# A change to a kernel

A Trainium2 kernel in raw Bass. Each change is traced through the code before it is run; then its result is given, and at the end why.

## The inputs

From the reference program:

~~~python
D_MODEL = 2048
BATCH = 1
SEQ = 256
DEPTH = 1
POOL_WINDOWS = (2, 4, 8, 16)
POOL_GROUPS = 4
POOL_GROUP_DIM = D_MODEL // 16
POOL_WIDTH = POOL_GROUPS * POOL_GROUP_DIM
GDN_HEAD_DIM = 128
GDN_HEADS = (3 * D_MODEL // 8) // GDN_HEAD_DIM
GDN_WIDTH = GDN_HEADS * GDN_HEAD_DIM
GDN_CONV = 4
GDN_CHUNK = 64
LRU_BLOCK_DIM = 128
LRU_WIDTH = D_MODEL - POOL_WIDTH - GDN_WIDTH
LRU_BLOCKS = LRU_WIDTH // LRU_BLOCK_DIM
LRU_CONV = 4
LRU_C = 8.0
IN_SIZES = (POOL_WIDTH, GDN_WIDTH, GDN_WIDTH, GDN_WIDTH, GDN_WIDTH, GDN_HEADS, GDN_HEADS, LRU_WIDTH, LRU_WIDTH)
IN_COLS = POOL_WIDTH + 4 * GDN_WIDTH + 2 * GDN_HEADS + 2 * LRU_WIDTH
D_FF = 3 * D_MODEL
FFN_CONV = 3
EPS = 1e-6
DEPTH_2 = 2
CHUNK = 64
Q_BLOCK = 128
N_BRANCH = 3
BRANCH_WIDTH = D_MODEL // 2
A_NOPE = 128
A_ROPE = 64
A_V = 128
A_HEADS = BRANCH_WIDTH // A_V
A_Q_RANK = D_MODEL // 4
A_KV_RANK = D_MODEL // 8
A_ROPE_THETA = 10000.0
B_DK = 64
B_DV = 128
B_HEADS = BRANCH_WIDTH // B_DV
B_ROT = B_DK // 4
def setup_inputs(seed=0):
    out = dict(first_inputs(seed))
    for name, value in second_inputs(seed + 1).items():
        if name != "x":
            out[name + "_2"] = value
    return out
def setup_inputs(seed=0):
    import zlib
    import numpy as np
    out = dict(_drawn_inputs(seed))
    spreads = {}
    factors = {'norm1_w': 3.225,
     'pool_b': 8.0,
     'gdn_norm_w': 5.776,
     'lru_conv_b': 2.809,
     'lru_ba': 8.0,
     'lru_bx': 8.0,
     'norm2_w': 3.378,
     'g_pre_2': 4.1,
     'a_g_cq_2': 8.0,
     'a_g_ckv_2': 8.0,
     'a_g_q_2': 8.0,
     'a_g_k_2': 8.0,
     'b_g_q_2': 8.0,
     'b_g_k_2': 8.0,
     'b_g_sub_2': 8.0,
     'c_g_q_2': 8.0,
     'c_g_k_2': 8.0,
     'c_rel_bias_2': 4.687}
    for name, (base, spread) in spreads.items():
        noise = np.random.default_rng([zlib.crc32(name.encode()), seed]).standard_normal(out[name].shape)
        drawn = base * np.exp(spread * noise) if base else spread * noise
        out[name] = jnp.asarray(drawn.astype(out[name].dtype))
    for name, factor in factors.items():
        out[name] = (out[name] * factor).astype(out[name].dtype)
    return out
~~~

## The kernel

This version passes the check below. Parts that the changes do not touch are left out, as marked.

~~~python
from contextlib import ExitStack
import concourse.bass as bass
import numpy as np
from concourse import mybir
F32 = mybir.dt.float32
F32R = mybir.dt.float32r
ALU = mybir.AluOpType
ACT = mybir.ActivationFunctionType
LN_EXP = "natural_log_exp_and_others"
P = 128
SEQ = 256
D = 2048
KT = D // P
DFF = 3 * D
EPS = 1e-6
UNIT = KT * P
# ... lines 17 to 21 left out
LB = 6
LRU_C = 8.0
MIX_POOL, MIX_GDN, MIX_LRU = 0, 4, 10
# ... lines 25 to 29 left out
B_GDN, B_POOL, B_LRU, B_WOUT, B_FFN = 0, 6, 7, 10, 14
FFN_BODIES = 12
# ... lines 32 to 80 left out
        S = Semaphores(nc)
# ... lines 82 to 84 left out
        def at_least(eng, name, value):
            if isinstance(value, int) and value <= 0:
                return
            eng.wait_ge(S[name], value)
# ... lines 89 to 96 left out
        ident, ones, ones64 = shared[:, 0:P], shared[:, P:2 * P], shared[:, 2 * P:3 * P]
        eps = sb("eps", 1)
# ... lines 99 to 101 left out
        bank = [ctx.enter_context(nc.psum_tensor(f"bank{i}", [P, 512], F32)) for i in range(2)]
        m = [ctx.enter_context(nc.psum_tensor(f"m{i}", [P, 512], F32)) for i in range(6)]
        def load_unit(sp, n, b, src, cols=UNIT):
# ... lines 105 to 111 left out
        def split_hi(act, n, b, cols=UNIT):
            at_least(act, f"raw_full{b}", 16 * n + 16)
            at_least(act, "unit_done", 4 * n + b - 1)
            for c in parts(cols):
                act.activation(w_hi[:, b % 2, c], raw[:, b, c], ACT.Copy).then_inc(S["hi_done"], 1)
        def split_lo_part(dve, n, b, k, cols=UNIT):
            c = parts(cols)[k]
            dve.wait_ge(S["hi_done"], 8 * n + 2 * b + k + 1)
            dve.tensor_tensor(w_lo[:, b % 2, c], raw[:, b, c], w_hi[:, b % 2, c].bitcast(F32),
                              ALU.subtract).then_inc(S["lo_done"], 1)
        def split_lo(dve, n, b, cols=UNIT):
            for k in range(2):
                split_lo_part(dve, n, b, k, cols)
        def unit(pe, n, b, act_of, outs, ready=None):
            total = sum(g[2] for g in outs)
            pe.wait_ge(S["lo_done"], 8 * n + 2 * b + 1)
            for o, t0, nt, start, stop in outs:
                for k in range(t0, t0 + nt):
                    if k == first_tiles(total):
                        pe.wait_ge(S["lo_done"], 8 * n + 2 * b + 2)
                    if ready is not None:
                        ready(k)
                    a_hi, a_lo = act_of(k)
                    c = slice(k * P, (k + 1) * P)
                    pe.matmul(o, w_hi[:, b % 2, c], a_hi, start=start and k == t0, stop=False)
                    pe.matmul(o, w_hi[:, b % 2, c], a_lo, start=False, stop=False)
                    last = pe.matmul(o, w_lo[:, b % 2, c], a_hi, start=False, stop=stop and k == t0 + nt - 1)
            last.then_inc(S["unit_done"], 1)
        def unit_tiles(pe, n, b, act_of, o, k0, k1):
            for k in range(k0, k1):
                if k in (0, first_tiles(KT)):
                    pe.wait_ge(S["lo_done"], 8 * n + 2 * b + (1 if k == 0 else 2))
                a_hi, a_lo = act_of(k)
                c = slice(k * P, (k + 1) * P)
                pe.matmul(o, w_hi[:, b % 2, c], a_hi, start=k == 0, stop=False)
                pe.matmul(o, w_hi[:, b % 2, c], a_lo, start=False, stop=False)
                last = pe.matmul(o, w_lo[:, b % 2, c], a_hi, start=False, stop=k == KT - 1)
            if k1 == KT:
                last.then_inc(S["unit_done"], 1)
        def of(buf, base=0):
            return lambda k: (buf[:, base + k, 0:SEQ], buf[:, base + k, SEQ:2 * SEQ])
# ... lines 153 to 160 left out
        def scaled(dve, dst, src):
            return dve.tensor_tensor(dst, src[:, 0:SEQ], rn[:, :], ALU.mult)
# ... lines 163 to 167 left out
        def add_squares(pool, j, width=SEQ):
# ... lines 169 to 183 left out
        def sum_squares(pe, j, width=SEQ):
# ... lines 185 to 195 left out
        def normed(pe, ns):
            return lambda k: pe.wait_ge(S["h_lo"], KT * ns + k + 1)
# ... lines 198 to 200 left out
def first_block(nc, t, ctx, S, g):
    sb, at_least = g["sb"], g["at_least"]
    load_unit, split_hi, split_lo, split_lo_part, unit, unit_tiles, of = (
        g[k] for k in ("load_unit", "split_hi", "split_lo", "split_lo_part", "unit", "unit_tiles", "of"))
    x, h, ident, ones, eps = (g[k] for k in ("x", "h", "ident", "ones", "eps"))
    bank, m, shared, mixed = g["bank"], g["m"], g["shared"], g["mixed"]
    gained_hi, gained_lo, scaled, normed, square_tile, add_squares, sum_squares, factor_act = (
        g[k] for k in ("gained_hi", "gained_lo", "scaled", "normed", "square_tile", "add_squares", "sum_squares",
                       "factor_act"))
    rn, tn, sqx = g["rn"], g["tn"], g["sqx"]
    with ExitStack() as scope:
# ... lines 212 to 216 left out
        v1 = buf("v1", V1_COLS)
        def vec(name, k=None, n=1):
            a, cols = V1[name]
            return v1[:, a:a + cols] if k is None else v1[:, bass.ds(a + k, n)]
# ... lines 221 to 245 left out
        oy, zs = buf("oy", SEQ), buf("zs", SEQ)
# ... lines 247 to 258 left out
        pd, py = sig, pre
# ... lines 260 to 322 left out
        def _(act):
# ... lines 324 to 392 left out
            def mix(j, side):
# ... lines 394 to 404 left out
                for k, (src, col) in enumerate(((0, egd), (0, bexpg), (2, beta))):
                    for p in range(2):
                        act.activation(kcols[:, 2 * k + p, :], m[1][:, (src + p) * P:(src + p + 1) * P], ACT.Copy,
                                       scale=col[:, p, bass.ds(j, 1)]).then_inc(S["kcols"], 1)
# ... lines 409 to 448 left out
            def gates(i):
                act.preload_act_table_set(LN_EXP)
                for s in range(2):
                    act.wait_ge(S["gate_mm"], 2 * i + s + 1)
                    for k in range(2):
                        act.activation(lg[:, s, k, :], m[s][:, k * SEQ:(k + 1) * SEQ], ACT.Exp, scale=-1.0,
                                       bias=neg_b[:, bass.ds(k * LB + 2 * i + s, 1)]).then_inc(S["lru_ge"], 1)
# ... lines 456 to 471 left out
            def blocks(i, mix):
                n = B_LRU + i
                for s in range(2):
# ... lines 475 to 481 left out
                    act.activation(conv_of[i][:, s, :], lru_in[s], ACT.Identity, bias=vec("lru_cb", blk),
                                   scale=vec("lru_conv", blk * 4 + 3)).then_inc(S["ltap0"], 1)
# ... lines 484 to 503 left out
            def way_out(i):
                for b in range(4):
                    split_hi(act, B_WOUT + i + (b + 1) // 4, (b + 1) % 4)
                    act.wait_ge(S[f"x_add{b % 2}"], 2 * i + b // 2 + 1)
                    square_tile(act, 0, 4 * i + b, b)
                    gained_hi(act, 1, 4 * i + b, vec("norm2", 4 * i + b))
# ... lines 510 to 514 left out
            def ffn_third(third, last):
                n0 = B_FFN + third * FFN_BODIES
                with act.Fori(0, 8) as i:
                    n = n0 + i
                    for s in range(2):
# ... lines 520 to 523 left out
                        act.activation(fg[:, s, :], pre[:, s, :], ACT.Copy,
                                       scale=vec("ffn_conv", 3 * pair + 2)).then_inc(S["ftap0"], 1)
# ... lines 526 to 547 left out
        def _(dve):
# ... lines 549 to 623 left out
            def window_sum(b):
                w = POOL_WINDOWS[b]
                dve.wait_ge(S["pool_u"], b + 1)
                src, at, k = pu[:, :], 1, 0
                while at < w:
# ... lines 629 to 633 left out
                    src, at, k = dst, 2 * at, k + 1
# ... lines 635 to 820 left out
            def recur(i):
# ... lines 822 to 829 left out
                two = bass.ds(MIX_LRU + 2 * i, 2)
# ... lines 831 to 878 left out
            def ffn_third(third, last):
                n0 = B_FFN + third * FFN_BODIES
# ... lines 881 to 923 left out
        def _(pe):
            def tr(out_, in_):
                return pe.transpose(out_, in_, ident)
            def free(i, b):
                at_least(pe, "u_done", 4 * i + b - 1)
# ... lines 929 to 933 left out
            def filler(n, free, first=0):
                at = [8 * first]
# ... lines 936 to 1090 left out
            def way_out(n, i, added, third=None):
                for b in range(4):
                    at_least(pe, f"x_add{b % 2}", added + 2 * i + b // 2)
                    if third is not None and b < 2:
                        up_done(third, b)
                    unit(pe, n, b, of(mixed), [(bank[b % 2][:, 0:SEQ], 0, KT, True, True)],
                         products(third) if third is not None and b == 0 else None)
# ... lines 1098 to 1105 left out
            def ffn_third(third, last):
                n0 = B_FFN + third * FFN_BODIES
# ... lines 1108 to 1133 left out
                with pe.Fori(1, 4) as i:
                    down(i, False)
            with pe.Fori(0, THIRDS - 1) as third:
                ffn_third(third, False)
            ffn_third(THIRDS - 1, True)
L_PRE, L_A, L_B, L_C, L_OUT, L_BODIES = 0, 2, 6, 22, 46, 50
L_COMB = (14, 30, 38)
F_PRE, F_A, F_COMB_A, F_B, F_COMB_B, F_C, F_COMB_C, F_OUT, F_ALL = 0, 6, 14, 30, 62, 78, 110, 126, 142
# ... lines 1142 to 1147 stand in the diff
V2_AT = KT
OUT_PARTS = ((0, 4), (4, 8), (8, 12), (12, 14), (14, 15), (15, 16))
def layer_constants():
# ... lines 1151 to 1157 left out
    def table(dim, theta, period):
# ... lines 1159 to 1161 left out
        cos, sin = np.ones((P, SEQ), f), np.zeros((P, SEQ), f)
# ... lines 1163 to 1168 left out
    mask = np.concatenate([np.where(np.arange(P)[None] // GC <= q, 0.0, NEG),
                           np.where(np.arange(SEQ)[None] // GC <= q + 2, 0.0, NEG)], 1).astype(np.float32)
# ... lines 1171 to 1177 stand in the diff
        g[k] for k in ("gained_hi", "gained_lo", "scaled", "normed", "square_tile", "add_squares", "sum_squares",
                       "factor_act"))
    with ExitStack() as scope:
# ... lines 1181 to 1195 left out
        p_t = buf("p_t", 3 * P)
        v_tok = buf("v_tok", [2, SEQ])
        zs = buf("zs2", [2, SEQ])
        bias_t = buf("bias_t", 3 * P)
        stat = buf("stat", [4, 4])
# ... lines 1201 to 1205 left out
        oy = buf("oy2", SEQ)
        lat_rs = sgy[:, 0:3, :]
        r1 = kr[:, :]
        def vec(l, name, n=None):
            a, cols = V2[name]
            return v2[:, bass.ds(l * V2_COLS + V2_AT + a, n or cols)]
# ... lines 1212 to 1220 left out
        def head_no(l, br, hd):
            return l * 3 * NH + br * NH + hd
        def v_no(l, br, i):
            return l * (2 * NH + NH // 2) + (0, NH // 2, NH // 2 + NH)[br] + i
# ... lines 1225 to 1228 left out
        def walk(eng, l, pair_body, head_body, comb_body, latents, pair_hooks, pair_tail, head_hooks, head_tail):
# ... lines 1230 to 1232 left out
            def later_pair(i):
                def hooks(k):
                    pair_tail(l, i - 2, k)
                    pair_hooks(l, i - 1, k)
                return hooks
            with eng.Fori(2, pairs) as i:
                pair_body(l, i, later_pair(i))
            head_body(l, BR_B, 0, later_pair(pairs))
            def second(k):
                pair_tail(l, pairs - 1, k)
                head_hooks(l, BR_B, 0, k)
            head_body(l, BR_B, 1, second)
            def later_head(br, i):
                def hooks(k):
                    head_hooks(l, br, i - 1, k)
                    head_tail(l, br, i - 2, k)
                return hooks
            def last_head(br, i):
                def hooks(k):
                    if k % 2 == 0:
                        step = 2 * (i % 2) + k // 2
                        if i < 2:
                            later_head(br, NH)(step)
                        else:
                            head_tail(l, br, NH - 1, step)
# ... lines 1258 to 1280 left out
        def _(sp):
# ... lines 1282 to 1312 left out
            for i, (a, b) in enumerate(OUT_PARTS):
                sp.wait_ge(S["bank0"], last + (b + 1) // 2)
                sp.wait_ge(S["bank1"], last + b // 2)
                sp.dma_start(out[:, a:b, :], x[:, a:b, :]).then_inc(S["out"], 16)
            sp.wait_ge(S["raw_full0"], 16 * (N_FIRST + NL * L_BODIES + 1))
            sp.wait_ge(S["out"], 16 * len(OUT_PARTS))
        @block.gpsimd
        def _(pool):
# ... lines 1321 to 1323 left out
            for k in range(KT):
                pool.tensor_tensor(x[:, k, :], x[:, k, :], r1, ALU.mult).then_inc(S["final_r"], 1)
# ... lines 1326 to 1331 stand in the diff
                    pool.tensor_tensor(zs[:, e, :], pre[:, 7 + e, :], sig[:, e, :], ALU.mult).then_inc(S["z_silu"], 1)
                with pool.Fori(0, NH // 2) as i:
                    for e in range(2):
                        T = head_no(l, BR_A, 2 * i + e)
                        gated(T, e, T if e == 0 else T - 1)
                with pool.Fori(0, NH) as i:
                    gated(head_no(l, BR_B, i), 0, head_no(l, BR_B, i))
                with pool.Fori(0, NH) as i:
                    pool.wait_ge(S["max0"], 2 * head_no(l, BR_C, i))
                    pool.dma_start(bias_t[:, :], t["bias"][l * NH + i, :, :]).then_inc(S["bias_in"], 16)
                    pool.wait_ge(S["bias_in"], 16 * (l * NH + i) + 16)
                    pool.tensor_tensor(bias_t[:, :], bias_t[:, :], mask, ALU.add).then_inc(S["bias_ok"], 1)
# ... lines 1344 to 1347 left out
        def _(act):
# ... lines 1349 to 1366 left out
            def norm(br, T, B=None):
# ... lines 1368 to 1371 left out
                act.activation(rs, m[0][:, :].rearrange("p (k s) -> p k s", k=2), ACT.Ln, bias=eps[:, 0:1],
                               scale=1.0 / (64 if br == BR_B else P)).then_inc(S["h_ln"], 1)
# ... lines 1374 to 1424 left out
            def head_hooks(l, br, j, k):
                T, B = head_no(l, br, j), b_no(l, j)
                if k == 0:
                    norm(br, T, B)
                elif k == 1:
                    z_sigmoid(T, 0)
                elif k == 2:
                    v_copy(T, v_no(l, br, j), m[0][:, 0:SEQ], v_tok[:, 0, :])
                    exponentials(br, T, B)
# ... lines 1434 to 1481 left out
            def comb_body(l, br, i, hooks, split_y=False):
                n = base(l) + L_COMB[br] + i
                for b in range(4):
                    split_hi(act, n + (b + 1) // 4, (b + 1) % 4, (HALF, UNIT)[b % 2])
                    hooks(b)
                    if b % 2 == 0:
                        act.wait_ge(S["bank0"], 2 * (n - N_FIRST) + b // 2 + 1)
                        act.activation(sg[:, b // 2, :], sg[:, b // 2, :], ACT.Sigmoid).then_inc(S["gate_sig"], 1)
                if split_y:
                    act.wait_ge(S["y_done"], l * 2 * KT + KT + 2 * i + 2)
                    act.activation(mid[:, bass.ds(2 * i + 8, 2), 0:SEQ], y[:, bass.ds(2 * i, 2), :], ACT.Copy).then_inc(S["y_hi"], 1)
# ... lines 1493 to 1501 stand in the diff
                        act.wait_ge(S["lam_ss"], l + 1)
# ... lines 1503 to 1531 stand in the diff
        def _(dve):
# ... lines 1533 to 1539 left out
            def z_one(T, e):
                dve.wait_ge(S["z_e"], T + 1)
                dve.tensor_scalar(sig[:, e, :], sig[:, e, :], 1e18, 1.0, ALU.min, ALU.add).then_inc(S["z_1p"], 1)
# ... lines 1543 to 1577 left out
            def divide(br, T, B):
# ... lines 1579 to 1582 left out
                dve.reciprocal(stat[:, 2, 0:nstat], stat[:, 1, 0:nstat]).then_inc(S["recip"], 1)
                dve.wait_ge(S["recip"], T + 1)
                if br == BR_B:
                    dve.tensor_scalar(stat[:, 2, 2:4], stat[:, 2, 2:4], lam[:, 4:5], None, ALU.mult).then_inc(S["b_lam"], 1)
                    dve.wait_ge(S["b_lam"], B + 1)
                for k, (a, b) in enumerate(((0, P), (P, 3 * P))):
                    dve.tensor_scalar(sc[:, 0, a:b], sc[:, 0, a:b], stat[:, 2, k:k + 1], None, ALU.mult).then_inc(S["p_norm"], 1)
                if br == BR_B:
                    dve.wait_ge(S["p_norm"], 2 * T + 2)
                    for k, (a, b) in enumerate(((0, P), (P, 3 * P))):
                        dve.scalar_tensor_tensor(sc[:, 0, a:b], sc[:, 1, a:b], stat[:, 2, 2 + k:3 + k], sc[:, 0, a:b],
                                                 ALU.mult, ALU.add).then_inc(S["b_diff"], 1)
            def gate_out(br, T, B, e):
                dve.wait_ge(S["o_mm"], T + 1)
                dve.wait_ge(S["lo_out"], T)
                dve.wait_ge(S["hi_out"], T)
                if br == BR_B:
                    dve.wait_ge(S["b_rs"], B + 1)
# ... lines 1601 to 1607 stand in the diff
                dve.tensor_tensor(mid[:, slot, SEQ:2 * SEQ], oy[:, :].unsqueeze(1), mid[:, slot, 0:SEQ].bitcast(F32),
                                  ALU.subtract).then_inc(S["lo_out"], 1)
            def pair_rope(pair):
# ... lines 1611 to 1615 left out
                for k, r in enumerate((slice(0, 64), slice(64, P))):
                    dve.tensor_tensor(qk[r, k, :], rope[r, 0, :], rope[r, 1, :], ALU.add).then_inc(S["qr_rope"], 1)
# ... lines 1618 to 1638 left out
            def head_hooks(l, br, j, k):
                T, B = head_no(l, br, j), b_no(l, j)
                if k == 0:
                    norm(l, br, T, B, 0)
                    z_one(T, 0)
                elif k == 1:
                    if br == BR_B:
                        rotate(T, B)
                elif k == 2:
                    maxima(br, T, B)
                else:
                    divide(br, T, B)
            def head_tail(l, br, j, k):
                T, B = head_no(l, br, j), b_no(l, j)
                if k == 2:
                    gate_out(br, T, B, 0)
                elif k == 3:
                    out_lo(T, place(br, j))
            def pair_body(l, i, hooks):
                n, pair = base(l) + L_A + i, l * (NH // 2) + i
                for b in range(4):
                    split_lo(dve, n + (b + 1) // 4, (b + 1) % 4, {1: UQ, 2: HALF}.get(b, UNIT))
                    hooks(b)
                    if b in (1, 2):
                        z_one(head_no(l, BR_A, 2 * i + b - 1), b - 1)
                    elif b == 3:
                        dve.wait_ge(S["qr_rs"], pair + 1)
                        dve.wait_ge(S["qr_pre"], pair + 1)
                        dve.scalar_tensor_tensor(rope[:, 0, :], pre[:, 2, :], gq[:, 1:2], ors, ALU.mult, ALU.mult).then_inc(S["qr_n"], 1)
                    if b < 2:
                        at_least(dve, "z_silu", head_no(l, BR_A, 2 * i))
                        evict(dve, n, b, pre[:, 7 + b, :])
            def head_body(l, br, i, hooks):
                n, T = base(l) + (L_B, L_C)[br - 1] + i, head_no(l, br, i)
                for b in range(4):
# ... lines 1674 to 1678 left out
                    elif b == 2:
                        dve.wait_ge(S["v_tr"], v_no(l, br, i))
# ... lines 1681 to 1683 left out
            def comb_body(l, br, i, hooks, split_y=False):
# ... lines 1685 to 1697 left out
                        dve.tensor_tensor(y[:, j, :], sg[:, s, :].unsqueeze(1), bank[1][:, 0:SEQ].unsqueeze(1), ALU.mult).then_inc(S["bank1"], 1)
                    else:
                        dve.tensor_tensor(yt[:, s, :], sg[:, s, :], bank[1][:, 0:SEQ], ALU.mult).then_inc(S["bank1"], 1)
                        dve.wait_ge(S["bank1"], 2 * (n - N_FIRST) + s + 1)
                        dve.tensor_tensor(y[:, j, :], y[:, j, :], yt[:, s, :].unsqueeze(1), ALU.add).then_inc(S["y_done"], 1)
                if split_y:
                    dve.wait_ge(S["y_done"], l * 2 * KT + KT + 2 * i + 2)
                    dve.wait_ge(S["y_hi"], 6 * l + i + 1)
                    two = bass.ds(2 * i + 8, 2)
                    dve.tensor_tensor(mid[:, two, SEQ:2 * SEQ], y[:, bass.ds(2 * i, 2), :], mid[:, two, 0:SEQ].bitcast(F32),
                                      ALU.subtract).then_inc(S["y_lo"], 1)
            for l in range(NL):
                n0 = base(l)
                def gains():
                    dve.wait_ge(S["v2_in"], 16)
                    dve.wait_ge(S["lam0_in"], 16)
                    for k, (name, scale) in enumerate((("aq_n", A_SCALE), ("aq_r", A_SCALE), ("bq", B_SCALE), ("cq_h", C_SCALE))):
                        dve.tensor_scalar(gq[:, k:k + 1], vec(l, name), scale, None, ALU.mult).then_inc(S["gq"], 1)
                    dve.tensor_scalar(gq[:, 4:5], vec(l, "bsub"), lam0[:, l, 1:2], None, ALU.mult).then_inc(S["gq"], 1)
                    lv = vec(l, "lam")
                    dve.tensor_tensor(lam[:, 0:2], lv[:, 0:4:2], lv[:, 1:4:2], ALU.mult).then_inc(S["lam_p"], 1)
                def lambdas():
                    dve.wait_ge(S["lam_e"], l + 1)
                    dve.tensor_tensor(lam[:, 4:5], lam[:, 3:4], lam[:, 2:3], ALU.subtract).then_inc(S["lam_d"], 1)
# ... lines 1722 to 1727 stand in the diff
                    if b == 0:
                        if l == 0:
                            final_factor()
                        dve.wait_ge(S["norm_r"], 2 * l + 9)
                    elif b == 1:
# ... lines 1733 to 1758 stand in the diff
                        dve.wait_ge(S["kr_s"], 2 * l + 2)
# ... lines 1760 to 1779 stand in the diff
        def _(pe):
            def lat(first, n):
                return lambda k: (mid[:, LAT + first + k % n, 0:SEQ], mid[:, LAT + first + k % n, SEQ:2 * SEQ])
            def free(n, b):
                pe.wait_ge(S[f"bank{b % 2}"], 2 * (n - N_FIRST) + b // 2)
            def norm(T, sums=ones):
# ... lines 1786 to 1788 left out
            def score(br, T, B, e):
                pe.wait_ge(S["max0"], 2 * T)
# ... lines 1791 to 1803 left out
            def transpose_v(V, heads, dst):
                pe.wait_ge(S["v_tok"], V)
# ... lines 1806 to 1809 left out
            def transpose_p(br, T, B):
                if br == BR_B:
                    pe.wait_ge(S["b_diff"], 2 * B + 2)
                else:
                    pe.wait_ge(S["p_norm"], 2 * T + 2)
                pe.wait_ge(S["p_t"], T)
# ... lines 1816 to 1829 stand in the diff
                    norm(T)
                    pe.wait_ge(S["qr_n"], pair + 1)
                    pe.matmul(m[1][:, 0:SEQ], rot_a, rope[:, 0, :], start=True, stop=True).then_inc(S["qr_rot"], 1)
                elif k == 1:
                    norm(T + 1)
                    pe.wait_ge(S["bank1"], 2 * (base(l) - N_FIRST) + 2 * (L_A + j) + 2)
                    transpose_v(v_no(l, BR_A, j), 2, m[4])
# ... lines 1837 to 1839 left out
                elif k == 2:
                    score(BR_A, T + 1, None, 1)
# ... lines 1842 to 1851 stand in the diff
                    pe.wait_ge(S["v_tok"], v_no(l, br, j))
                    norm(T, ones if br == BR_C else ones64)
                elif k == 1:
                    if br == BR_B:
                        pe.wait_ge(S["qk_n"], 2 * T + 2)
                        pe.matmul(m[1][:, :], rot_b, rope.rearrange("p k s -> p (k s)"), start=True, stop=True).then_inc(S["b_rot"], 1)
                elif k == 2:
                    pe.wait_ge(S["h_ln"], T + 1)
                    transpose_v(v_no(l, br, j), 1, m[0])
                    score(br, T, B, 0)
            def head_tail(l, br, j, k):
                T, B = head_no(l, br, j), b_no(l, j)
# ... lines 1864 to 1870 stand in the diff
            def pair_body(l, i, hooks):
                n, pair = base(l) + L_A + i, l * (NH // 2) + i
                for b in range(4):
                    hooks(b)
                    if b == 3:
                        pe.wait_ge(S["qr_sq"], pair + 1)
                        pe.matmul(m[1][:, SEQ:2 * SEQ], ones64, osq, start=True, stop=True).then_inc(S["qr_ss"], 1)
                        pe.wait_ge(S["v_tok"], v_no(l, BR_A, i))
                    free(n, b)
# ... lines 1880 to 1889 stand in the diff
                n = base(l) + (L_B, L_C)[br - 1] + i
                for b in range(4):
                    hooks(b)
                    free(n, b)
                    unit(pe, n, b, of(h), [(bank[b % 2][:, 0:SEQ], 0, KT, True, True)])
            def comb_body(l, br, i, hooks, split_y=False):
                n = base(l) + L_COMB[br] + i
                for b in range(4):
                    hooks(b)
                    free(n, b)
                    if b % 2 == 0:
                        unit(pe, n, b, of(h), [(bank[0][:, 0:SEQ], 0, KT, True, True)])
                        continue
                    if b == 1:
                        pe.wait_ge(S["lo_out"], head_no(l, br, NH))
# ... lines 1905 to 1931 stand in the diff
                walk(pe, l, pair_body, head_body, comb_body, latents, pair_hooks, pair_tail, head_hooks, head_tail)
# ... lines 1933 to 1949 stand in the diff
def rows(v, n):
    return v.reshape(n, P).T
# ... lines 1952 to 1954 left out
def first_layout(i):
    w_in = i["w_in"][0]
    cat = np.concatenate
    at = np.cumsum([0, 512, 768, 768, 768, 768, 6, 6, 768, 768])
    part = [w_in[:, a:b] for a, b in zip(at[:-1], at[1:])]
# ... lines 1960 to 1974 left out
    v1 = cat([rows(i["norm1_w"][0], KT), rows(i["norm2_w"][0], KT), rows(i["final_norm_w"], KT), conv,
# ... lines 1976 to 1986 left out
def layer_layout(i):
    cat = np.concatenate
    full, kr, uq, ukv, br, v2, bias = [], [], [], [], [], [rows(i["final_norm_w"], KT)], []
    cuts = np.cumsum([0, 512, 256, 64] + [1024] * 5 + [1024] * 4 + [3 * D])
    for l in range(NL):
        w = i["w_in_2"][l]
        cq, ckv, k_r, az, bq, bk, bv, bz, cqh, ck, cv, cz, gate = [w[:, a:b] for a, b in zip(cuts[:-1], cuts[1:])]
# ... lines 1994 to 2037 left out
~~~

## The check

Each version is built for the chip and then run in the instruction-level simulator with its race detector on. The run must end, and the outputs must be finite and agree with the reference within bounds. A version can fail by a data race, a semaphore race, a deadlock, NaN or inf, wrong values, a read of memory that it has not written, or a refusal by the build. The simulator fills memory that was never written with NaN and refuses most reads of bytes that still belong to an earlier tile.

## Change 1, to the kernel above

~~~diff
--- before.py
+++ after.py
@@ -1142,6 +1142,7 @@
 HALF, UQ = 8 * P, 12 * P
 CQ, CKV, AKR = 0, 4, 6
 LAT = 8
+LATENT = ((0, 4), (4, 2), (6, 1))
 A_SCALE, B_SCALE, C_SCALE = 192.0 ** -0.5, 64.0 ** -0.5, 128.0 ** -0.5
 BR_A, BR_B, BR_C = 0, 1, 2
 SLOT = (0, 8, 0)
@@ -1171,7 +1172,8 @@
     return np.concatenate([rot(64, 32), rot(64, 8), mask, *table(64, 10000.0, 64), *table(16, 500000.0, 64)], 1)
 def hybrid_layers(nc, t, out, ctx, S, g):
     sb, at_least = g["sb"], g["at_least"]
-    load_unit, split_hi, split_lo, unit, of = (g[k] for k in ("load_unit", "split_hi", "split_lo", "unit", "of"))
+    load_unit, split_hi, split_lo, unit, unit_tiles, of = (
+        g[k] for k in ("load_unit", "split_hi", "split_lo", "unit", "unit_tiles", "of"))
     x, h, ident, ones, ones64, eps = (g[k] for k in ("x", "h", "ident", "ones", "ones64", "eps"))
     bank, m, sqx, tn, rn, mid = (g[k] for k in ("bank", "m", "sqx", "tn", "rn", "mixed"))
     gained_hi, gained_lo, scaled, normed, square_tile, add_squares, sum_squares, factor_act = (
@@ -1326,6 +1328,13 @@
                 pool.wait_ge(S["final_r"], k + 1)
                 pool.tensor_scalar(x[:, k, :], x[:, k, :], v2[:, k:k + 1], None, ALU.mult).then_inc(S["final"], 1)
             for l in range(NL):
+                def latent_add(k, src, count):
+                    pool.wait_ge(S["lat_sq"], 7 * l + src - 8 + 1)
+                    at_least(pool, "lat_acc", 4 * l + count)
+                    pool.tensor_tensor(y[:, k, :], y[:, k, :], y[:, src, :], ALU.add).then_inc(S["lat_acc"], 1)
+                for src in (9, 10, 11):
+                    latent_add(8, src, src - 9)
+                latent_add(12, 13, 3)
                 def gated(T, e, last):
                     pool.wait_ge(S["z_sig"], T + 1)
                     at_least(pool, "o_gated", last)
@@ -1493,9 +1502,31 @@
             for l in range(NL):
                 n0 = base(l)
                 act.preload_act_table_set(LN_EXP)
+                def latent_square(b):
+                    if b < 6:
+                        act.wait_ge(S[f"bank{b % 2}"], 2 * l * L_BODIES + b // 2 + 1)
+                    else:
+                        act.wait_ge(S["kr_raw"], l + 1)
+                    act.activation(y[:, 8 + b, :], y[:, b, :], ACT.Square).then_inc(S["lat_sq"], 1)
+                def latent_factor(part):
+                    src, width = ((m[0][:, 0:SEQ], 4 * P), (m[0][:, SEQ:2 * SEQ], 2 * P), (m[1][:, 0:SEQ], 64))[part]
+                    act.wait_ge(S["lat_ss"], 3 * l + part + 1)
+                    act.activation(lat_rs[:, part, :], src, ACT.Ln, bias=eps[:, 0:1], scale=1.0 / width).then_inc(S["lat_ln"], 1)
+                    act.wait_ge(S["lat_ln"], 3 * l + part + 1)
+                    act.activation(lat_rs[:, part, :], lat_rs[:, part, :], ACT.Exp, scale=-0.5).then_inc(S["lat_rs"], 1)
+                def latent_hi(part):
+                    at, n = LATENT[part]
+                    act.wait_ge(S["lat_n"], 7 * l + at + n)
+                    act.activation(mid[:, LAT + at:LAT + at + n, 0:SEQ], y[:, 8 + at:8 + at + n, :], ACT.Copy).then_inc(S["lat_hi"], 1)
                 for b in range(8):
                     cols = {5: HALF, 6: HALF}.get(b, UNIT)
                     split_hi(act, n0 + (b + 1) // 4, (b + 1) % 4, cols)
+                    if 1 <= b <= 6:
+                        latent_square(b - 1)
+                    if b == 6:
+                        latent_factor(0)
+                    elif b == 7:
+                        latent_hi(0)
                     if l == 0 and b == 0:
                         final_factor()
                     if b == 4:
@@ -1503,29 +1534,27 @@
                         act.activation(lam[:, 2:4], m[1][:, 0:2], ACT.Exp).then_inc(S["lam_e"], 1)
                 def latents(k):
                     if k == 0:
-                        act.wait_ge(S["bank0"], 2 * l * L_BODIES + 4)
-                        act.wait_ge(S["bank1"], 2 * l * L_BODIES + 4)
-                        for a, b in ((0, 4), (4, 6), (6, 7)):
-                            act.activation(y[:, 8 + a:8 + b, :], y[:, a:b, :], ACT.Square).then_inc(S["lat_sq"], 1)
+                        latent_square(6)
+                        latent_factor(1)
                     elif k == 1:
-                        act.wait_ge(S["lat_ss"], l + 1)
-                        for k, (src, width) in enumerate(((m[0][:, 0:SEQ], 4 * P), (m[0][:, SEQ:2 * SEQ], 2 * P), (m[1][:, 0:SEQ], 64))):
-                            act.activation(lat_rs[:, k, :], src, ACT.Ln, bias=eps[:, 0:1], scale=1.0 / width).then_inc(S["lat_ln"], 1)
-                        act.wait_ge(S["lat_ln"], 3 * l + 3)
-                        act.activation(lat_rs[:, :, :], lat_rs[:, :, :], ACT.Exp, scale=-0.5).then_inc(S["lat_rs"], 1)
-                        act.wait_ge(S["lat_n"], 7 * l + 7)
-                        act.activation(mid[:, LAT:LAT + 6, 0:SEQ], y[:, 8:14, :], ACT.Copy).then_inc(S["lat_hi"], 1)
+                        latent_hi(1)
+                        latent_factor(2)
                 walk(act, l, pair_body, head_body, comb_body, latents, pair_hooks, pair_tail, head_hooks, head_tail)
+                split_hi(act, n0 + L_OUT, 1)
                 act.wait_ge(S["y_done"], (l + 1) * 2 * KT)
                 for c in range(2):
                     act.activation(mid[:, 4 * c:4 * c + 4, 0:SEQ], y[:, 8 + 4 * c:12 + 4 * c, :], ACT.Copy).then_inc(S["y_hi"], 1)
-                with act.Fori(0, 4) as i:
+                def way_out(i, first):
                     for b in range(4):
-                        split_hi(act, n0 + L_OUT + i + (b + 1) // 4, (b + 1) % 4)
+                        if not first or b > 0:
+                            split_hi(act, n0 + L_OUT + i + (b + 1) // 4, (b + 1) % 4)
                         if l + 1 < NL:
                             act.wait_ge(S[f"bank{b % 2}"], 2 * (l * L_BODIES + L_OUT + i) + b // 2 + 1)
                             square_tile(act, l + 2, 4 * i + b, b)
                             gained_hi(act, l + 3, 4 * i + b, gain(l + 1, 4 * i + b))
+                way_out(0, True)
+                with act.Fori(1, 4) as i:
+                    way_out(i, False)
                 if l + 1 < NL:
                     factor_act(act, 2 * l + 9, l + 2, rn[:, :])
         @block.vector
@@ -1601,7 +1630,7 @@
                     dve.scalar_tensor_tensor(oy[:, :], m[2][:, 0:SEQ], gq[:, 4:5], ors, ALU.mult, ALU.mult).then_inc(S["b_on"], 1)
                     dve.wait_ge(S["b_on"], B + 1)
                 dve.wait_ge(S["z_silu"], T + 1)
-                dve.tensor_tensor(oy[:, :], oy[:, :] if br == BR_B else m[2][:, 0:SEQ], zs[:, e, :], ALU.mult).then_inc(S["o_gated"], 1)
+                dve.tensor_tensor(oy[:, :], oy[:, :] if br == BR_B else m[2][:, e * SEQ:(e + 1) * SEQ], zs[:, e, :], ALU.mult).then_inc(S["o_gated"], 1)
             def out_lo(T, slot):
                 dve.wait_ge(S["hi_out"], T + 1)
                 dve.wait_ge(S["o_gated"], T + 1)
@@ -1722,6 +1751,20 @@
                     dve.wait_ge(S["lam_d"], 2 * l + 1)
                     dve.tensor_tensor(lam[:, 4:5], lam[:, 4:5], lam0[:, l, 0:1], ALU.subtract).then_inc(S["lam_d"], 1)
                     dve.wait_ge(S["lam_d"], 2 * l + 2)
+                def latent_normed(part):
+                    dve.wait_ge(S["lat_rs"], 3 * l + part + 1)
+                    gains_of = (vec(l, "cq"), vec(l, "ckv"), vec(l, "ak_r"))[part]
+                    at, n = LATENT[part]
+                    for k in range(n):
+                        dve.scalar_tensor_tensor(y[:, 8 + at + k, :], y[:, at + k, :], gains_of[:, k:k + 1], lat_rs[:, part, :],
+                                                 ALU.mult, ALU.mult).then_inc(S["lat_n"], 1)
+                def latent_lo(part):
+                    at, n = LATENT[part]
+                    two = slice(LAT + at, LAT + at + n)
+                    dve.wait_ge(S["lat_hi"], 2 * l + part + 1)
+                    dve.wait_ge(S["lat_n"], 7 * l + at + n)
+                    dve.tensor_tensor(mid[:, two, SEQ:2 * SEQ], y[:, 8 + at:8 + at + n, :], mid[:, two, 0:SEQ].bitcast(F32),
+                                      ALU.subtract).then_inc(S["lat_lo"], 1)
                 for b in range(8):
                     n = n0 + b // 4
                     split_lo(dve, n0 + (b + 1) // 4, (b + 1) % 4, {5: HALF, 6: HALF}.get(b, UNIT))
@@ -1733,26 +1776,26 @@
                         gains()
                     elif b == 5:
                         lambdas()
-                    if b < 6:
+                    if b < 4:
                         evict(dve, n, b % 4, y[:, b, :])
-                    elif b == 7:
+                    elif b < 6:
+                        dve.wait_ge(S["unit_done"], 4 * n + b - 4 + 1)
+                        scaled(dve, y[:, b, :], bank[b % 2]).then_inc(S[f"bank{b % 2}"], 2)
+                    elif b == 6:
+                        latent_normed(0)
+                    else:
                         dve.wait_ge(S["unit_done"], 4 * n + 4)
-                        scaled(dve, y[:, 6, :], bank[0]).then_inc(S["bank0"], 1)
-                dve.tensor_copy(stat[:, 3, 3:4], eps[:, 0:1]).then_inc(S["bank1"], 1)
+                        scaled(dve, y[:, 6, :], m[3]).then_inc(S["kr_raw"], 1)
                 def latents(k):
-                    if k == 1:
+                    if k == 0:
+                        latent_lo(0)
+                        latent_normed(1)
+                    elif k == 1:
+                        latent_lo(1)
+                        latent_normed(2)
+                    elif k == 2:
                         dve.wait_ge(S["const2_in"], 16)
-                        dve.wait_ge(S["lat_rs"], l + 1)
-                        for k in range(4):
-                            dve.scalar_tensor_tensor(y[:, 8 + k, :], y[:, k, :], vec(l, "cq")[:, k:k + 1], lat_rs[:, 0, :], ALU.mult, ALU.mult).then_inc(S["lat_n"], 1)
-                        for k in range(2):
-                            dve.scalar_tensor_tensor(y[:, 12 + k, :], y[:, 4 + k, :], vec(l, "ckv")[:, k:k + 1], lat_rs[:, 1, :], ALU.mult, ALU.mult).then_inc(S["lat_n"], 1)
-                        dve.scalar_tensor_tensor(y[:, 14, :], y[:, 6, :], vec(l, "ak_r"), lat_rs[:, 2, :], ALU.mult, ALU.mult).then_inc(S["lat_n"], 1)
-                        dve.wait_ge(S["lat_hi"], l + 1)
                         dve.wait_ge(S["lat_n"], 7 * l + 7)
-                        dve.tensor_tensor(mid[:, LAT:LAT + 6, SEQ:2 * SEQ], y[:, 8:14, :], mid[:, LAT:LAT + 6, 0:SEQ].bitcast(F32),
-                                          ALU.subtract).then_inc(S["lat_lo"], 1)
-                    elif k == 3:
                         dve.wait_ge(S["kr_rot"], l + 1)
                         dve.tensor_tensor(y[:, 15, :], m[5][:, 0:SEQ], sin_a, ALU.mult).then_inc(S["kr_s"], 1)
                         dve.tensor_tensor(y[:, 14, :], y[:, 14, :], cos_a, ALU.mult).then_inc(S["kr_s"], 1)
@@ -1760,20 +1803,25 @@
                         dve.wait_ge(S["final"], KT)
                         dve.tensor_tensor(kr[:, :], y[:, 14, :], y[:, 15, :], ALU.add).then_inc(S["kr"], 1)
                 walk(dve, l, pair_body, head_body, comb_body, latents, pair_hooks, pair_tail, head_hooks, head_tail)
+                split_lo(dve, n0 + L_OUT, 1)
                 for c in range(2):
                     dve.wait_ge(S["y_hi"], 6 * l + c + 5)
                     dve.tensor_tensor(mid[:, 4 * c:4 * c + 4, SEQ:2 * SEQ], y[:, 8 + 4 * c:12 + 4 * c, :],
                                       mid[:, 4 * c:4 * c + 4, 0:SEQ].bitcast(F32), ALU.subtract).then_inc(S["y_lo"], 1)
-                with dve.Fori(0, 4) as i:
+                def way_out(i, first):
                     n = n0 + L_OUT + i
                     for b in range(4):
-                        split_lo(dve, n + (b + 1) // 4, (b + 1) % 4)
+                        if not first or b > 0:
+                            split_lo(dve, n + (b + 1) // 4, (b + 1) % 4)
                         dve.wait_ge(S["unit_done"], 4 * n + b + 1)
                         ft = bass.ds(4 * i + b, 1)
                         dve.tensor_tensor(x[:, ft, :], x[:, ft, :], bank[b % 2][:, 0:SEQ].unsqueeze(1), ALU.add).then_inc(S[f"bank{b % 2}"], 1)
                         if l + 1 < NL:
                             dve.wait_ge(S[f"bank{b % 2}"], 2 * (l * L_BODIES + L_OUT + i) + b // 2 + 1)
                             gained_lo(dve, l + 3, 4 * i + b, gain(l + 1, 4 * i + b))
+                way_out(0, True)
+                with dve.Fori(1, 4) as i:
+                    way_out(i, False)
                 dve.wait_ge(S["bank0"], 2 * (l + 1) * L_BODIES)
                 dve.wait_ge(S["bank1"], 2 * (l + 1) * L_BODIES)
         @block.tensor
@@ -1816,14 +1864,14 @@
                 for k in range(3):
                     mm = pe.transpose(m[5][:, k * P:(k + 1) * P], sc[:, 0, k * P:(k + 1) * P], ident)
                 mm.then_inc(S["p_tr"], 1)
-            def product(T, V, e):
+            def product(T, V, e, gated):
                 pe.wait_ge(S["p_t"], T + 1)
                 pe.wait_ge(S["v_tok"], V + 1)
-                pe.wait_ge(S["o_gated"], T)
-                v0, v1 = v_tok[:, e, 0:P], v_tok[:, e, P:2 * P]
-                pe.matmul(m[2][:, P:2 * P], v1, p_t[:, 2 * P:3 * P], start=True, stop=False)
-                pe.matmul(m[2][:, P:2 * P], v0, p_t[:, P:2 * P], start=False, stop=True)
-                pe.matmul(m[2][:, 0:P], v0, p_t[:, 0:P], start=True, stop=True).then_inc(S["o_mm"], 1)
+                at_least(pe, "o_gated", gated)
+                v0, v1, o = v_tok[:, e, 0:P], v_tok[:, e, P:2 * P], e * SEQ
+                pe.matmul(m[2][:, o + P:o + 2 * P], v1, p_t[:, 2 * P:3 * P], start=True, stop=False)
+                pe.matmul(m[2][:, o + P:o + 2 * P], v0, p_t[:, P:2 * P], start=False, stop=True)
+                pe.matmul(m[2][:, o:o + P], v0, p_t[:, 0:P], start=True, stop=True).then_inc(S["o_mm"], 1)
             def pair_hooks(l, j, k):
                 T, pair = head_no(l, BR_A, 2 * j), l * (NH // 2) + j
                 if k == 0:
@@ -1842,10 +1890,10 @@
                     transpose_p(BR_A, T, None)
                 else:
                     transpose_p(BR_A, T + 1, None)
-                    product(T, v_no(l, BR_A, j), 0)
+                    product(T, v_no(l, BR_A, j), 0, T)
             def pair_tail(l, j, k):
                 if k == 0:
-                    product(head_no(l, BR_A, 2 * j + 1), v_no(l, BR_A, j), 1)
+                    product(head_no(l, BR_A, 2 * j + 1), v_no(l, BR_A, j), 1, head_no(l, BR_A, 2 * j))
             def head_hooks(l, br, j, k):
                 T, B = head_no(l, br, j), b_no(l, j)
                 if k == 0:
@@ -1864,7 +1912,7 @@
                 if k == 0:
                     transpose_p(br, T, B)
                 elif k == 1:
-                    product(T, v_no(l, br, j), 0)
+                    product(T, v_no(l, br, j), 0, T)
                 elif k == 2 and br == BR_B:
                     pe.wait_ge(S["b_sq"], B + 1)
                     pe.matmul(m[1][:, 0:SEQ], ones, osq, start=True, stop=True).then_inc(S["b_ss"], 1)
@@ -1880,10 +1928,11 @@
                     if b < 2:
                         unit(pe, n, b, of(h), [(bank[b][:, 0:SEQ], 0, KT, True, True)])
                     elif b == 2:
-                        pe.wait_ge(S["lat_lo"], l + 1)
+                        pe.wait_ge(S["lat_lo"], 2 * l + 1)
                         unit(pe, n, 2, lat(CQ, 4), [(bank[0][:, 0:SEQ], 0, 4, True, True), (bank[0][:, SEQ:2 * SEQ], 4, 4, True, True),
                                                     (m[1][:, 0:SEQ], 8, 4, True, True)])
                     else:
+                        pe.wait_ge(S["lat_lo"], 2 * l + 2)
                         unit(pe, n, 3, lat(CKV, 2), [(bank[1][:, 0:SEQ], 0, 2, True, True), (bank[1][:, SEQ:2 * SEQ], 2, 2, True, True),
                                                      (m[4][:, 0:SEQ], 4, 2, True, True), (m[4][:, SEQ:2 * SEQ], 6, 2, True, True)])
             def head_body(l, br, i, hooks):
@@ -1905,27 +1954,35 @@
                     unit(pe, n, b, of(mid, SLOT[br]), [(bank[1][:, 0:SEQ], 0, 8, True, True)])
             for l in range(NL):
                 n0 = base(l)
+                def latent_sum(part):
+                    if part < 2:
+                        pe.wait_ge(S["lat_acc"], 4 * l + (3, 4)[part])
+                        pe.matmul(m[0][:, part * SEQ:(part + 1) * SEQ], ones, y[:, (8, 12)[part], :], start=True,
+                                  stop=True).then_inc(S["lat_ss"], 1)
+                    else:
+                        pe.wait_ge(S["lat_sq"], 7 * l + 7)
+                        pe.wait_ge(S["lam_e"], l + 1)
+                        pe.matmul(m[1][:, 0:SEQ], ones64, y[:, 14, :], start=True, stop=True).then_inc(S["lat_ss"], 1)
                 for b in range(8):
                     n, bb = n0 + b // 4, b % 4
                     if b == 3:
                         pe.wait_ge(S["lam_p"], l + 1)
                         pe.matmul(m[1][:, 0:2], ones64, lam[:, 0:2], start=True, stop=True).then_inc(S["lam_ss"], 1)
-                    if b == 7:
-                        unit(pe, n, bb, of(h, 8), [(bank[0][:, 0:SEQ], 0, 8, False, True)])
+                    if b == 6:
+                        latent_sum(0)
+                        at_least(pe, "max0", 2 * head_no(l, BR_A, 0))
+                        unit(pe, n, bb, of(h), [(m[3][:, 0:SEQ], 0, 8, True, False)])
+                    elif b == 7:
+                        unit(pe, n, bb, of(h, 8), [(m[3][:, 0:SEQ], 0, 8, False, True)])
                     else:
                         free(n, bb)
-                        nt = 8 if b == 6 else KT
-                        unit(pe, n, bb, of(h), [(bank[bb % 2][:, 0:SEQ], 0, nt, True, b != 6)], normed(pe, l + 2) if b == 0 else None)
+                        unit(pe, n, bb, of(h), [(bank[bb % 2][:, 0:SEQ], 0, KT, True, True)], normed(pe, l + 2) if b == 0 else None)
                 def latents(k):
-                    if k == 1:
-                        pe.wait_ge(S["lat_sq"], 3 * l + 3)
-                        for k in range(4):
-                            pe.matmul(m[0][:, 0:SEQ], ones, y[:, 8 + k, :], start=k == 0, stop=k == 3)
-                        for k in range(2):
-                            pe.matmul(m[0][:, SEQ:2 * SEQ], ones, y[:, 12 + k, :], start=k == 0, stop=k == 1)
-                        pe.wait_ge(S["lam_e"], l + 1)
-                        pe.matmul(m[1][:, 0:SEQ], ones64, y[:, 14, :], start=True, stop=True).then_inc(S["lat_ss"], 1)
-                    elif k == 3:
+                    if k == 0:
+                        latent_sum(1)
+                    elif k == 1:
+                        latent_sum(2)
+                    elif k == 2:
                         pe.wait_ge(S["lat_n"], 7 * l + 7)
                         pe.wait_ge(S["const2_in"], 16)
                         pe.matmul(m[5][:, 0:SEQ], rot_a, y[:, 14, :], start=True, stop=True).then_inc(S["kr_rot"], 1)
@@ -1933,17 +1990,21 @@
                 def split_parts(k):
                     k = (k + 8) % KT
                     return mid[:, k, 0:SEQ], mid[:, k, SEQ:2 * SEQ]
-                def y_split(k):
-                    if k in (0, 8, 12):
-                        pe.wait_ge(S["y_lo"], 6 * l + {0: 4, 8: 5, 12: 6}[k])
-                def way_out(i, first):
+                def way_out(i, b0):
                     n = n0 + L_OUT + i
-                    for b in range(4):
+                    for b in range(b0, 4):
                         free(n, b)
-                        unit(pe, n, b, split_parts, [(bank[b % 2][:, 0:SEQ], 0, KT, True, True)], y_split if first and b == 0 else None)
-                way_out(0, True)
+                        unit(pe, n, b, split_parts, [(bank[b % 2][:, 0:SEQ], 0, KT, True, True)])
+                n = n0 + L_OUT
+                for k0, k1, lo in ((0, 8, 4), (8, 12, 5), (12, 16, 6)):
+                    for b in range(2):
+                        if k0 == 0:
+                            free(n, b)
+                        pe.wait_ge(S["y_lo"], 6 * l + lo)
+                        unit_tiles(pe, n, b, split_parts, bank[b][:, 0:SEQ], k0, k1)
+                way_out(0, 2)
                 with pe.Fori(1, 4) as i:
-                    way_out(i, False)
+                    way_out(i, 0)
                 if l + 1 < NL:
                     sum_squares(pe, l + 2)
 OUTER = ((1, SEQ, D), "float32")
~~~

### Trace

1. The diff, in order.
- `LATENT` is added, and `unit_tiles` is fetched from `g`.
- Pool gains `latent_add` on y[8..13], with semaphores `lat_sq` and `lat_acc`.
- ACT spreads squares, factors and copies over the pre-bodies and hooks (`lat_sq`, `lat_ss`, `lat_ln`, `lat_rs`, `lat_n`, `lat_hi`, `kr_raw`), and pulls `split_hi` of way-out block 1 forward.
- DVE: `gate_out` reads half `e` of m[2]; `latent_normed`/`latent_lo` are added; bank increments are 2 at b=4 and b=5; unit 6/7 is evicted from m[3].
- PE: `product` writes half `e` of m[2] under a new `gated` wait; `latent_sum` uses m[0] and m[1]; units 6/7 go to m[3]; way-out blocks 0 and 1 are interleaved.

2. Bank counts. Do the pre-bodies still give 4 per bank? b=0..3 give two to each bank, b=4 adds 2 to bank0, and b=5 adds 2 to bank1, so each reaches 4. `free` at the next body asks 2*(n-N_FIRST) = 4 for l=0. The ACT wait for square 4 is `b // 2 + 1` = 3, met by the jump from 2 to 4. The removed `stat[:, 3, 3:4]` copy supplied only the bank1 count. Closed.

3. Pool adds. For l=0, src 9 waits `lat_sq` 2, 10 waits 3, 11 waits 4, and 13 waits 6. The chained `lat_acc` waits are none, 1, 2, 3. For l=1 the bases are 7 and 4, matching 7 squares and 4 adds per layer. ACT writes y[8+b] before each wait passes. All operands are SBUF, legal for GpSimd. `latent_normed(0)` overwrites y[8..11] only after `lat_rs`, hence after `lat_ss` and `lat_acc` 3, so Pool's reads are over.

4. Can the new chain lock? PE `latent_sum(0)` before unit 6 needs squares 0..3, issued by ACT through iteration 4. ACT iteration 6 issues `split_hi` for unit 7 first, then square 5 and factor 0. DVE iteration 6 splits unit 7 low before `latent_normed(0)`. Hook 0: PE sum 1, ACT square 6 (`kr_raw` from DVE iteration 7) and factor 1, DVE lo 0 and normed 1. Hook 1: ACT hi 1 waits `lat_n` 6; PE sum 2 waits `lat_sq` 7; ACT factor 2; DVE lo 1, normed 2. Hook 2: PE waits `lat_n` 7 and rotates. Every producer is earlier on its queue, so no cycle appears.

5. Unit b=2 of the pair body now waits only `lat_lo` 2l+1 and writes m[1][:, 0:SEQ]. Could that overwrite the sum factor 2 still reads? `hooks(2)` comes first, and PE waits there for `lat_n` 7l+7, which follows `lat_rs` 3 and the Ln. That line orders it.

6. m[3]: for l=1 the write waits `max0` at 2*head_no, as the score bank does. The kr eviction signals `kr_raw`, square 6 follows, and PE waits `lat_sq` 7 in hook 1 before any score. For l=0 the guard drops out at zero; earlier users of m[3] are in omitted lines.

7. Interleaved way-out. ACT splits block 1 after `unit_done` >= 4n; DVE splits it before the last `y_lo` steps. PE runs tiles 0-8 for both banks, then 8-12, then 12-16, with `start` only at k=0 and separate banks, so no flag clearing crosses. `unit_done` rises once per block at k1=16, block 0 first. Both y counts (4, 5, 6) are produced before PE requires them. ACT skips b=0 only in the first trip, and b=3 of that trip splits the next body's block 0. Sound.

8. m[0] halves. ACT factor 0 reads m[0][:, 0:SEQ] after `lat_ss` 3l+1. PE `latent_sum(1)` writes m[0][:, SEQ:2*SEQ] after `lat_acc` 4l+4. What orders the two? `lat_acc` 4 comes from square 5, which ACT issues before the Ln. Between them PE runs units 6 and 7, whose `lo_done` waits derive from `split_hi(6)` and `split_hi(7)`, also before the Ln. `hooks(0)` stands before `free(n, b)`. No PE wait covers `lat_ln`. Both accesses touch one 2 KiB bank, partitions 0-127. The Trainium skill's PSUM page says TensorE writing while ScalarE reads the same bank and quadrant collides even at disjoint columns. The 48 matmuls in between make real overlap unlikely but do not order it.

9. m[2] halves. The old product waited `o_gated` T for its own T, so head T+1 waited until gate T had finished. Now `product(head_no(l, BR_A, 2 * j + 1), ..., 1, head_no(l, BR_A, 2 * j))` waits only `o_gated` >= T, i.e. all heads before T. For j=0, l=0 the threshold is 0 and `at_least` waits for nothing. Product 0 writes columns 0-255, DVE `gate_out` reads them, and product 1 writes columns 256-511. A middle pair, j=2, has T=4: product 5 waits `o_gated` 4, while gate 4 makes it 5. For the last pair, j=3, product 7 waits 6, while gate 6 makes it 7. No bytes overlap, but the bank does.

10. Does another wait order gate T before product T+1? The remaining ones are `p_t` >= T+2 and `v_tok`. The `p_t` copy must follow `o_mm` T+1, but its engine and its place against `gate_out` for a pair stand in omitted lines. The unit between them depends on `lo_done` issued earlier. Nothing printed closes it. The PSUM page's rule is to guard by bank × quadrant, and this loosened threshold drops the printed guard.

11. Weighing. Byte-level dependencies, counts and queue order hold in steps 2 to 7. What remains is a shared bank touched by two engines without an edge: step 8 from printed waits, step 9 subject to the unseen copy. m[0] is met first. If only overlapping bytes or actual simultaneity count, the version would probably run clean with correct values. The forecast is a PSUM bank conflict, with considerable doubt.

Verdict before the run: it fails with a data race (chance of passing: 48 in 100).

### Result

The version failed with a data race.

~~~text
PsumBankConflict: PSUM bank conflict (core 0): PE WRITE(m0) and the earlier Activation READ(m0) both use PSUM bank 2, partitions 0-31, and nothing orders them: the earlier instruction is Activation instruction #921 and engine PE is only synchronized with Activation instructions through #920.
Prior Instruction I-7688 : ACT Activation wait:S[lat_ss]>=1 out=[dt.float32@sgy_set:[[1024, 128], [1, 256]]] in=[dt.float32@m0_set:[[512, 128], [1, 256]], dt.float32@eps_set:[[1, 128], [1, 1]], 0.001953125, 0] func=ActivationFunctionType.Ln  update:S[lat_ln]++1
Current Instruction I-14409 :  PE Matmult wait:S[lat_acc]>=4 out=[dt.float32@m0_set+256:[[512, 128], [1, 256]]] in=[dt.float32@y_set+3072:[[4096, 128], [1, 256]], dt.float32@shared_set+128:[[384, 128], [1, 128]]] start_tensor_calc=True stop_tensor_calc=True tile_size=(128, 128) tile_position=(0, 0)  update:S[lat_ss]++1
~~~

## Trying a fix

Step 8 found this: the `lat_acc` >= 4 matmul writing m[0] columns 256-511 has no edge from Activation #921, the Ln that raises `lat_ln` to 1. PE needs `lat_ln` 3l+1 before part 1. Step 9's product T+1 has the same slip in m[2] and needs `o_gated` T+1, whatever left-out lines order.

~~~diff
--- before.py
+++ after.py
@@ -1894,5 +1894,5 @@
             def pair_tail(l, j, k):
                 if k == 0:
-                    product(head_no(l, BR_A, 2 * j + 1), v_no(l, BR_A, j), 1, head_no(l, BR_A, 2 * j))
+                    product(head_no(l, BR_A, 2 * j + 1), v_no(l, BR_A, j), 1, head_no(l, BR_A, 2 * j + 1))
             def head_hooks(l, br, j, k):
                 T, B = head_no(l, br, j), b_no(l, j)
@@ -1958,4 +1958,5 @@
                     if part < 2:
                         pe.wait_ge(S["lat_acc"], 4 * l + (3, 4)[part])
+                        at_least(pe, "lat_ln", 3 * l + part)
                         pe.matmul(m[0][:, part * SEQ:(part + 1) * SEQ], ones, y[:, (8, 12)[part], :], start=True,
                                   stop=True).then_inc(S["lat_ss"], 1)
~~~

Part 1 waits for `lat_ln` 1 or 4, which ACT's first Ln supplies in iteration 6 without needing sum 1, so no cycle arises. Part 0 waits for nothing or for 3, complete from the previous layer. The second product regains its old threshold at its old place, while gate T needs only product T. The risk is a further fault hidden behind this stop, chiefly the early use of m[3] or the moved splits, whose helpers are partly left out. Chance of passing: 77 in 100.

The patched version passed the check.

The run confirms that PE's `lat_ln` wait cures the m[0] fault with a real edge and no deadlock; the patched version was not run on a chip. The m[2] hunk was not tested alone, so that product T+1 "needs" `o_gated` T+1 "whatever left-out lines order" is not shown: left-out lines may already give that order. If they do not, the hunk gives up overlapping product T+1 with gate T, the use of the split halves. "gate T needs only product T" is false: `gate_out` also waits for `lo_out`, `hi_out` and `z_silu`.

## Why change 1 failed

The deciding rule is in the message and in the Trainium skill's page on PSUM: accesses of two engines to one bank and quadrant need an order, even at disjoint columns. Before the change PE wrote all the latent sums in hook 1 and raised `lat_ss` once after the last, so ACT read m[0] only when both halves were complete.

By that page, TensorE writing while ScalarE reads the same bank and quadrant raises PSUM_COLLISION and mostly corrupts the read, so a chip is exposed if the two overlap.

The trace in hindsight. Step 8 decided it: "`lat_acc` 4 comes from square 5, which ACT issues before the Ln", and "No PE wait covers `lat_ln`". The doubt in step 11, whether only overlapping bytes or actual simultaneity count, is settled: the check stops at two unordered accesses to one bank and quadrant without either.

The failing run stopped at m[0], and the patched version already had the stricter `o_gated` wait, so no run tested the m[2] suspicion of steps 9 and 10; step 10 rested on left-out lines. Step 6 left the layer 0 users of m[3] to omitted lines, and the patched version passed with the writes of units 6 and 7 to m[3] unchanged.

To carry over. When one group of sums is split into parts that share a PSUM bank and quadrant, check that each later TensorE write is ordered, by its own wait or through a chain of waits, against the other engine's read of the earlier part. A wait on the new sum's inputs may vouch only for instructions queued before that read.
